# A change to a kernel

A Trainium2 kernel in raw Bass. Each change is traced through the code before it is run; then its result is given, and at the end why.

## The inputs

From the reference program:

~~~python
D_MODEL = 1024
BATCH = 1
SEQ = 256
DEPTH = 2
N_MIXERS = 2
N_HEADS = 16
HEAD_DIM = D_MODEL // N_HEADS
BLOCK_Q = 128
POOL_WINDOWS = (2, 4, 8, 16)
N_POOL_GROUPS = len(POOL_WINDOWS)
POOL_GROUP = D_MODEL // N_POOL_GROUPS
D_FF = 2816
PLE_DIM = 256
EPS = 1e-6
N_MIXERS_2 = 3
HEAD_DIM_2 = 64
N_HEADS_2 = D_MODEL // HEAD_DIM_2
D_FF_2 = 4 * D_MODEL
ROPE_THETA = 10000.0
NORM_EPS = 1e-6
NEG_INF = -1e30
NSA_KV_GROUPS = 4
NSA_CMP_LEN = 32
NSA_CMP_STRIDE = 16
NSA_CMP_HIDDEN = 4 * HEAD_DIM_2
NSA_SEL_LEN = 64
NSA_TOP_N = 16
NSA_WINDOW = 512
NSA_SEL_QBLOCK = 32
NSA_FORCE_BONUS = 1000.0
FOX_QBLOCK = 128
SWA_KV_HEADS = 2
SWA_WINDOW = 128
BAND_QBLOCK = 128
N_LAYERS_A = len(range(0, DEPTH, N_MIXERS_2))
N_LAYERS_B = len(range(1, DEPTH, N_MIXERS_2))
N_LAYERS_C = len(range(2, DEPTH, N_MIXERS_2))
_drawn_inputs = setup_inputs
def setup_inputs(seed=0):
    out = dict(first_inputs(seed))
    for name, value in second_inputs(seed + 1).items():
        if name != "x":
            out[name + "_2"] = value
    return out
def setup_inputs(seed=0):
    import zlib
    import numpy as np
    out = dict(_drawn_inputs(seed))
    spreads = {}
    factors = {'q_norm': 4.208, 'k_norm': 4.619, 'norm_ple': 5.321}
    for name, (base, spread) in spreads.items():
        noise = np.random.default_rng([zlib.crc32(name.encode()), seed]).standard_normal(out[name].shape)
        drawn = base * np.exp(spread * noise) if base else spread * noise
        out[name] = jnp.asarray(drawn.astype(out[name].dtype))
    for name, factor in factors.items():
        out[name] = (out[name] * factor).astype(out[name].dtype)
    return out
~~~

## The kernel

This version passes the check below. Parts that the changes do not touch are left out, as marked.

~~~python
from contextlib import ExitStack
import numpy as np
import concourse.bass as bass
from concourse import mybir
P = 128
TOKENS, DM = 256, 1024
TT = TOKENS // P
KC = DM // P
HEADS, DH = 16, 64
PAIRS = HEADS // 2
SLOT_HEAD = (0, 2, 1, 3)
PAIRED_HALVES = [(0, False), (2, True), (3, True), (1, False), (2, False), (0, True), (3, False), (1, True)]
GROUPS = 4
HG = HEADS // GROUPS
PLE = 256
D_FF, D_MLP = 2816, 4096
# ... lines 17 to 25 stand in the diff
NCMP = (TOKENS - CMP_LEN) // CMP_STRIDE + 1
NWIN = GROUPS * NCMP
WINP = 64
CPAD = 32
CMP_HID = 256
EPS = 1e-6
QSCALE = DH ** -0.5
NEG = -1e30
UNIT = 2048
RAW, RING = 3, 6
MLP_TURN, MLP_TURNS = 6, 2
FFN_U = 3 * FFN_BLOCKS
MLP_U = 2 * MLP_BLOCKS
STAGES = [
    ("ffn", FFN_U), ("stick", 16), ("ffn", FFN_U), ("ple", 5),
    ("ffn", FFN_U), ("pool", 6), ("ffn", FFN_U), ("ple", 5),
    ("nsa", 19), ("mlp", MLP_U), ("fox", 17), ("mlp", MLP_U),
]
CONST = {}
_at = 0
for _name, _n in [("ident", P), ("after_neg", P), ("ones_neg", 1), ("ones", 1),
                  ("mask", 2 * P), ("cmp_mask", TT * CPAD),
                  ("cmp_valid", TT), ("head_block", HG), ("pick", HEADS)]:
    CONST[_name] = (_at, _n)
    _at += _n
NCONST = _at
COLS = {}
_at = 0
for _name, _n in [("gains", 12 * KC), ("post_gains", 4 * KC), ("pool_scale", KC), ("q_gain", 1), ("k_gain", 1), ("cmp_pos", 2 * CMP_LEN // 2),
                  ("cmp_w2", 2 * 2 * DH), ("b_f", 1)]:
    COLS[_name] = (_at, _n)
    _at += _n
NCOLS = _at
QKV = 0
QT, KT = 6144, 8192
SQUARES = 4096
ACT_AT = 10240
NSA_EXP, NSA_TURNED = 0, 1536
NSA_WIN = 3072
NSA_K, NSA_V = NSA_WIN, NSA_WIN + 960
NSA_DUP = 9216
TABLE = 4992
GATES = 5888
CMP_K = 5984
NSA_KV = 9216
NARENA = 11264
NSA_TABLE = {"cos": (0, TOKENS), "sin": (TOKENS, TOKENS), "swap": (2 * TOKENS, P), "dup": (2 * TOKENS + P, 2 * P)}
NTABLE = 2 * TOKENS + 3 * P
NSA_ROUND = [("slc", 0), ("win", 0), ("cmp", None), ("slc", 1), ("win", 1)]
NSA_JOBS = 4 * len(NSA_ROUND)
def nsa_job(n):
    i, thread = divmod(n, 2)
    br, pair = NSA_ROUND[i % len(NSA_ROUND)]
    return thread, 2 * (i // len(NSA_ROUND)) + thread, br, pair
POST = ("nsa", "fox", "mlp")
class Signal:
    def __init__(self, nc, ctx, name, free=0):
        self.sem = ctx.enter_context(nc.semaphore(name))
        self.free = free
        self.seen = {}
    def due(self, who, step=1, turn=None):
        v = self.seen.get(who, 0 if who == "pe" else self.free) + step
        self.seen[who] = v
        if turn is not None:
            v = v + turn.i * turn.each[self]
        return self.sem, v
class Turn:
    def __init__(self, i, each, units):
        self.i, self.each, self.units = i, each, units
def network_kernel(nc, stream, x_in, consts_in, cols_in, p_in, count_in, table_in, out):
    f32, f32r = mybir.dt.float32, mybir.dt.float32r
    ALU, ACT, AX = mybir.AluOpType, mybir.ActivationFunctionType, mybir.AxisListType
    stages = STAGES
    starts, units_total = [], 0
    norm_of, norms_total = [], 0
    for kind, n in stages:
        starts.append(units_total)
        units_total += n
        norm_of.append(norms_total)
        norms_total += 1
    ctx = ExitStack()
    with ctx:
        def sb(name, cols, dt=f32):
            return ctx.enter_context(nc.sbuf_tensor(name, [P, cols], dt))
# ... lines 110 to 120 stand in the diff
        sil = sb("sil", TT * 512)
        spare = sb("spare", 512)
        def hid_of(s):
            hi, lo = HID_MOVE.get(s, (0, 0))
            return hid[:, hi:HID + hi], hid[:, HID + P + lo:2 * HID + P + lo]
        def hT_of(s):
            hi, lo = H_MOVE.get(s, (0, 0))
            return hT[:, hi:KC * TOKENS + hi], hT[:, KC * TOKENS + lo:2 * KC * TOKENS + lo]
        hid_hi, hid_lo = hid_of(None)
        hT_hi, hT_lo = hT_of(None)
        R = spare[:, 0:TOKENS]
        ROOTS = [spare[:, tok * P:(tok + 1) * P] for tok in range(TT)]
        ps = ctx.enter_context(nc.psum_tensor("ps", [P, 8 * 512], f32))
        def bank(b, a=0, n=512):
            return ps[:, b * 512 + a:b * 512 + a + n]
        def at(off, n):
            return arena[:, off:off + n]
        def f(ap):
            return ap.bitcast(f32)
        NST = [(at(0, 1024), at(3584, 512)), (at(ACT_AT, 1024), at(KT + 512, 512))]
        LOGS = sil[:, 0:1024], spare[:, 0:512]
        LOGW = [(at(2048, 1024), at(3072, 512)), (at(QT, 1024), at(KT, 512)),
                (at(1024, 1024), at(QT + 1024, 512)), (at(KT + 1024, 1024), at(QT + 1536, 512))]
        STICK_BANKS = {3: (1, 0), 4: (6, 7), 5: (6, 7)}
        STICK_HEADS = (6, 3, 6, 3)
        def table(name, a=0, n=None):
            o, m = NSA_TABLE[name]
            return at(TABLE + o + a, m - a if n is None else n)
        QS = [sil[:, 0:512], sil[:, 512:1024]]
        GATES_T, HIDC = at(NSA_TURNED + 768, TOKENS), at(NSA_WIN + 256, 2 * CMP_HID)
        HIDK, HIDV = at(NSA_WIN + 768, 256), at(ACT_AT, 1024)
        CMP_V = at(NSA_WIN + 896, 1024)
        IDENT_M = spare[:, 256:320].bitcast(mybir.dt.bfloat16)
        MASK_M = spare[:, 320:384].bitcast(mybir.dt.bfloat16)
        def exps(n):
            o = NSA_EXP + n % 2 * 768
            return at(o, 512), at(o + 512, 256)
        def turned_of(n):
            o = NSA_TURNED + n % 2 * 768
            return at(o, 512), at(o + 512, 256)
        def two_banks(b):
            return ps[:, b * 512:(b + 2) * 512].rearrange("p (r x) -> p r x", r=2)
        def cmp_turned(thread):
            return at(NSA_WIN + thread * 256, 256)
        def pair_of_chunks(tensor, q):
            return tensor[:, q // 2 * 4 * TOKENS:(q // 2 + 1) * 4 * TOKENS].rearrange("p (a b t) -> p a b t", a=2, b=2)[:, :, q % 2]
        LOGF, LOG1P = at(ACT_AT, TOKENS), at(ACT_AT + TOKENS, TOKENS)
        MINUS_C = spare[:, TOKENS:2 * TOKENS]
        FORGET, PICK = hid_hi[:, 512:512 + TOKENS], hid_hi[:, 768:768 + HEADS]
        HEADS_1 = at(2048, 512)
        def K(name, a=0, n=None):
            o, m = CONST[name]
            return const[:, o + a:o + a + (m - a if n is None else n)]
        def C(name, a=0, n=None):
            o, m = COLS[name]
            return cols[:, o + a:o + a + (m - a if n is None else n)]
        def xs(c, n=1):
            return X[:, c * TOKENS:(c + n) * TOKENS]
        def chunk(t, c, n=1):
            return t[:, c * TOKENS:(c + n) * TOKENS]
        def pool_u(hid, h, half, tok, a, n):
            return hid[:, tok * 512 + a:tok * 512 + a + n] if half == 0 else h[:, DM + tok * 512 + a:DM + tok * 512 + a + n]
        def pooled_chunk(hid, h, g, c, n=1):
            return chunk(h, 2 * g + c, n) if g < 2 else chunk(hid, 2 * (g - 2) + c, n)
        def heads_chunk(hid, h, k, n=1):
            return chunk(hid if k < 2 else h, k, n)
        def out_bank(b):
            return bank(4 + b)
        def out_of(kind, b):
            return bank(0) if kind == "nsa" and b == 3 else out_bank(b)
        def turned_bank(c):
            return bank((4, 6, 2, 3)[c // 2], c % 2 * TOKENS, TOKENS)
        def rows_of_out(b):
            return at(b % 2 * DM + b // 2 * 512, 512)
        def lhs(t, c, tok):
            return t[:, c * TOKENS + tok * P:c * TOKENS + (tok + 1) * P]
        def unit_cols(t, u, a, n):
            s = (u % RING) * UNIT
            return t[:, s + a:s + a + n]
        ident = K("ident")
# ... lines 201 to 207 left out
        def S(name, free=0):
# ... lines 209 to 214 left out
        x_ready, normed, squares_ready = S("x_ready"), S("normed"), S("squares_ready")
# ... lines 216 to 219 left out
        hT_full, hT_hi_done, hT_ready = S("hT_full"), S("hT_hi_done"), S("hT_ready")
# ... lines 221 to 280 left out
        def _(pe):
# ... lines 282 to 284 left out
            def three(dst, a_hi, a_lo, b_hi, b_lo, start, stop, begun=None):
                mm = nc.tensor.matmul(dst, a_hi, b_hi, start=start, stop=False, skip_group_check=True)
                if begun:
                    mm.then_inc(begun.sem, 1)
                nc.tensor.matmul(dst, a_hi, b_lo, start=False, stop=False, skip_group_check=True)
                return nc.tensor.matmul(dst, a_lo, b_hi, start=False, stop=stop, skip_group_check=True)
            def columns(us, fresh=False, mid={}, own=None, before={}):
                per = KC // len(us)
                b0 = 2 * (blocks_done[me] % 3)
                banks = (b0, b0 + 1) if own is None else own
# ... lines 295 to 299 left out
                for k in range(KC):
# ... lines 301 to 308 left out
                    for tok in range(TT):
                        if k == 0 and tok in before:
                            pe.wait_ge(*before[tok])
                        mm = three(bank(banks[tok]), lhs(hT_hi, k, tok), lhs(hT_lo, k, tok), unit_cols(w_hi, u, a, 512),
                                   unit_cols(w_lo, u, a, 512), k == 0, k == KC - 1)
# ... lines 314 to 317 left out
            def tile3(dst, u, a, b_hi, b_lo, start, stop):
                return three(dst, unit_cols(w_hi, u, a, P), unit_cols(w_lo, u, a, P), b_hi, b_lo, start, stop)
            def half(b0, m):
                return bank(b0 + m // 2, (m % 2) * TOKENS, TOKENS)
            def up(us, b0, tiles, full, fresh, t=None, mid={}, h=(hT_hi, hT_lo)):
                per = KC // len(us)
                for k in range(KC):
# ... lines 325 to 331 left out
                    for m in range(tiles):
                        mm = tile3(half(b0, m), u, ((k % per) * tiles + m) * P, chunk(h[0], k), chunk(h[1], k),
# ... lines 334 to 338 left out
            def project(u):
                pe.wait_ge(*hT_ready.due(me, GROUPS))
                for k in range(KC):
                    for m in range(KC):
                        v = u + 2 * (k // 4) + m // 4
                        if m % 4 == 0 and k % 4 == 0:
                            unit_ready(v)
                        mm = tile3(half(4, m), v, ((k % 4) * 4 + m % 4) * P, chunk(hT_hi, k), chunk(hT_lo, k),
                                   k == 0 and m % 2 == 0, k == KC - 1)
                        if (k, m) in ((3, 3), (3, KC - 1), (KC - 1, 4), (KC - 1, KC - 1)):
                            mm.then_inc(unit_used.sem, 1)
                        elif k == KC - 1 and m % 2 == 1:
                            mm.then_inc(acc_full.sem, 1)
            def project_rows(u, k, hi, lo, mid={}, banks=range(4)):
                for b in banks:
                    if b in mid:
                        mid[b]()
                    v, tok = u + 2 * (k // 4) + b // 2, b % 2
                    if k % 4 == 0 and tok == 0:
                        unit_ready(v)
                    a = k % 4 * 512
                    mm = three(out_bank(b), hi[:, tok * P:(tok + 1) * P], lo[:, tok * P:(tok + 1) * P], unit_cols(w_hi, v, a, 512),
                               unit_cols(w_lo, v, a, 512), k == 0, k == KC - 1, unit_used if (k, b) == (KC - 1, 3) else None)
                    if (k, b) in ((3, 1), (3, 3), (KC - 1, 3)):
                        mm.then_inc(unit_used.sem, 1)
                    elif k == KC - 1:
                        mm.then_inc(acc_full.sem, 1)
            def turn_rows():
                for tok, copied in enumerate((copied_act, copied_dve)):
                    pe.wait_ge(*rows_copied.due(me))
                    pe.wait_ge(*copied.due(me))
                    for c in range(KC):
                        mm = nc.tensor.matmul(turned_bank(c)[:, tok * P:(tok + 1) * P], at(tok * DM + c * P, P), ROOTS[tok],
                                              start=True, stop=True, skip_group_check=True)
                        if tok == 1 and c % 2 == 1:
                            mm.then_inc(turned.sem, 1)
            def rstd_reads(s):
                return norm_of[s] + 1 - sum(kind in ("stick", "pool", "ffn") for kind, _ in stages[:s])
            def spread(b):
                pe.wait_ge(*rstd_ready.due(me))
                for tok in range(TT):
                    mm = nc.tensor.matmul(bank(b, TOKENS + tok * P, P), rstd[:, tok:tok + 1].broadcast_to((P, P)), ident, start=True, stop=True, skip_group_check=True)
                mm.then_inc(rstd_full.sem, 1)
            def sums(s):
                if s:
                    pe.wait_ge(x_ready.sem, KC * s)
                else:
                    pe.wait_ge(const_in.sem, 16)
                squares_ready.due(me, 4)
                pe.wait_ge(*squares_added.due(me))
                for tok in range(TT):
                    mm = nc.tensor.matmul(bank(7, tok * P, P), at(SQUARES + tok * P, P), K("ones").broadcast_to((P, P)), start=tok == 0, stop=True, skip_group_check=True)
                mm.then_inc(sums_full.sem, 1)
            def down(s, u, h, first, last, t=None, mid={}):
                high, rest = hid_of(s)
                unit_ready(u, t)
                pe.wait_ge(*hid_split.due(me, turn=t))
                for b in range(4):
                    if b in mid:
                        mid[b]()
                    for c in range(HC):
                        for m in (2 * b, 2 * b + 1):
                            mm = tile3(half(4, m), u, c * DM + m * P, chunk(high, h + c), chunk(rest, h + c),
                                       first and c == 0 and m % 2 == 0, last and c == HC - 1)
                    if b == 3:
                        mm.then_inc(unit_used.sem, 1)
                    elif last:
                        mm.then_inc(acc_full.sem, 1)
            def down_tiles(u, h, banks, first=False, last=False):
                for b in banks:
                    for c in range(HC):
                        mm = three(out_bank(b), lhs(hid_hi, h + c, b % 2), lhs(hid_lo, h + c, b % 2), unit_cols(w_hi, u, c * DM + b // 2 * 512, 512),
                                   unit_cols(w_lo, u, c * DM + b // 2 * 512, 512), first and c == 0, last and c == HC - 1)
                    if last and b < 3:
                        mm.then_inc(acc_full.sem, 1)
                    elif b == 3:
                        mm.then_inc(unit_used.sem, 1)
            def down_rows(u, h, first, t=None):
                unit_ready(u, t)
                pe.wait_ge(*hid_split.due(me, turn=t))
                down_tiles(u, h, range(4), first)
            def down_rows_last(u, h):
                for i in range(2):
                    unit_ready(u + i)
                    pe.wait_ge(*hid_split.due(me))
                    down_tiles(u + i, h[i], (0, 2), last=i == 1)
# ... lines 425 to 430 stand in the diff
                            mid[k]()
                        u, a = us[k // 4], k % 4 * 512
                        if s == 0 and u < 3:
                            if k % 4 == 3:
                                unit_ready(u)
                            else:
                                pe.wait_ge(*piece_lo.due(me))
                        elif k % 4 == 0:
                            unit_ready(u, t)
# ... lines 440 to 446 stand in the diff
                        if k % 4 == 3:
                            mm.then_inc(unit_used.sem, 1)
                def turn(j, t=None):
                    pe.wait_ge(*rows_ready.due(me, turn=t))
                    for c in range(HC):
                        for tok in range(TT):
                            mm = nc.tensor.transpose(bank(2 * (j % 2), c * TOKENS + tok * P, P), at(ACT_AT + tok * 256 + c * P, P), ident)
                    mm.then_inc(rows_turned.sem, 1)
                def one(j, u, t=None, mid={}, in_down={}):
                    up_rows([u, u + 1], 2 * (j % 2), j == 0, t, mid)
                    if j:
                        down(s, u + 2, 0, j == 1, False, t, in_down)
                one(0, u0, mid={6: lambda: sums(s)} if s else {})
                rstd_ready.due(me)
                one(1, u0 + 2, mid={4: lambda: turn(0)} if s else {1: lambda: sums(s), 6: lambda: turn(0)})
                u = u0 + 5
                with pe.Fori(0, 4) as i:
                    t = Turn(i, {hid_split: 2, rows_ready: 2}, 6)
                    for b in range(2):
                        one(2 + b, u + 3 * b, t, {1: lambda: turn(1 + b, t)})
                hid_split.due(me, 2 * 3)
                rows_ready.due(me, 2 * 3)
                u += 24
                one(FFN_BLOCKS - 1, u, mid={1: lambda: turn(FFN_BLOCKS - 2)}, in_down={2: lambda: turn(FFN_BLOCKS - 1)})
                down(s, u + 3, HC, False, True)
            def mlp(s, u0):
                h = hT_of(s)
                for k in range(KC):
                    if k == 0:
                        unit_ready(u0 + 1)
                    pe.wait_ge(*hT_ready.due(me))
                    for j in range(2):
                        for m in range(2):
                            mm = tile3(half(j, m), u0 + j, (2 * k + m) * P, chunk(h[0], k), chunk(h[1], k), k == 0 and m == 0, k == KC - 1)
                        if k == KC - 1:
                            mm.then_inc(unit_used.sem, 1)
                sums(s)
                up([u0 + 2], 2, 2, None, False, mid={3: lambda: spread(7)}, h=h)
                down_rows(u0 + 3, 0, True)
                u = u0 + 4
                with pe.Fori(0, MLP_TURNS) as i:
                    t = Turn(i, {hid_split: MLP_TURN}, 2 * MLP_TURN)
                    for b in range(MLP_TURN):
                        up([u + 2 * b], b % 3, 2, None, False, t, h=h)
                        down_rows(u + 2 * b + 1, (b + 1) % 2 * HC, False, t)
                hid_split.due(me, MLP_TURN * (MLP_TURNS - 1))
                u += 2 * MLP_TURN * MLP_TURNS
                up([u], 0, 2, None, False, h=h)
                down_rows(u + 1, HC, False)
                down_rows_last(u + 2, (0, HC))
            def columns_t(us, fresh=False, mid={}):
                b0 = 2 * (blocks_done[me] % 3)
                blocks_done[me] += 1
                for tok in range(TT):
                    pe.wait_ge(*proj_free[tok].due(me))
                up(us, b0, 4, proj_full, fresh, None, mid)
            def head(off, h, a=0, n=TOKENS):
                r = DH * (h % 2)
                return arena[r:r + DH, off + (h // 2) * TOKENS + a:off + (h // 2) * TOKENS + a + n]
            def A(b0, h, a, n):
                return ps[:, b0 * 512 + h * 256 + a:b0 * 512 + h * 256 + a + n]
            def stick(s, u0):
                def transpose_half(off, b):
                    pe.wait_ge(*qn_ready.due(me))
                    for p in range(PAIRS // 2):
                        for tok in range(TT):
                            mm = nc.tensor.transpose(bank(b + p // 2, (p % 2) * TOKENS + tok * P, P), at(off + tok * 512 + p * P, P), ident)
                        if p % 2 == 1:
                            mm.then_inc(qk_full.sem, 1)
                def scores(g):
                    if g:
                        pe.wait_ge(z_used.sem, g)
                    pe.wait_ge(tr_act.sem, 2 * (g // 2 + 1))
                    pe.wait_ge(tr_dve.sem, 2 * (g // 2 + 1))
                    for s, later in PAIRED_HALVES:
                        h = HG * g + SLOT_HEAD[s]
                        if later:
                            if s == 0:
                                pe.wait_ge(*odd_done.due(me))
                            mm = nc.tensor.matmul(bank(5, s * P, P), head(KT, h, P, P), head(QT, h, P, P), start=True, stop=True)
# ... lines 527 to 561 left out
                def output(ks, ms):
                    for k in ks:
                        pe.wait_ge(hT_ready.sem, heads_before + k // 2 + 1)
                        for m in ms:
# ... lines 566 to 568 left out
                            mm = tile3(half(4, m), v, ((k % 4) * 4 + m % 4) * P, chunk(hT_hi, k), chunk(hT_lo, k),
# ... lines 570 to 615 left out
            def fox(s, u0):
                heads_before = hT_ready.seen[me] + KC
                def unit(i, mid={}):
# ... lines 619 to 628 left out
                    for k in range(KC):
                        if k in mid:
                            mid[k]()
                        for m in range(2):
                            if i % 3 < 2:
                                mm = tile3(half(b, m), u, (2 * k + m) * P, chunk(hT_hi, k), chunk(hT_lo, k), k == 0 and m == 0, k == KC - 1)
                            else:
                                mm = three(half(b, m), lhs(hT_hi, k, m), lhs(hT_lo, k, m), unit_cols(w_hi, u, k * 256, 256),
                                           unit_cols(w_lo, u, k * 256, 256), k == 0 and m == 0, k == KC - 1)
                    mm.then_inc(unit_used.sem, 1)
                def logits_and_first():
                    for k in range(KC):
# ... lines 641 to 643 left out
                        mm = tile3(half(0, 0), u0, k * P, chunk(hT_hi, k), chunk(hT_lo, k), k == 0, k == KC - 1)
                        if k == KC - 1:
                            mm.then_inc(unit_used.sem, 1)
                        for m in range(2):
                            mm = tile3(half(1, m), u0 + 1, (2 * k + m) * P, chunk(hT_hi, k), chunk(hT_lo, k), k == 0 and m == 0, k == KC - 1)
# ... lines 649 to 703 left out
                def output(u):
# ... lines 705 to 710 left out
                    def tiles(k, mid={}, banks=range(4)):
                        if k % 2 == 0:
                            pe.wait_ge(hT_ready.sem, heads_before + k // 2 + 1)
                        project_rows(u, k, heads_chunk(hid_hi, hT_hi, k), heads_chunk(hid_lo, hT_lo, k), mid, banks)
# ... lines 715 to 741 left out
            def nsa(s, u0):
# ... lines 743 to 749 left out
                def unit(i, b, mid={}):
                    u = u0 + i
                    unit_ready(u)
                    for k in range(KC):
                        if k in mid:
                            mid[k]()
                        for m in range(2):
                            mm = tile3(half(b, m), u, (2 * k + m) * P, chunk(hT_hi, k), chunk(hT_lo, k), k == 0 and m == 0, k == KC - 1)
                    mm.then_inc(unit_used.sem, 1)
                def values(i, b, mid={}):
                    u = u0 + i
                    unit_ready(u)
                    for k in range(KC):
                        if k in mid:
                            mid[k]()
                        for m in range(2):
                            mm = three(half(b, m), lhs(hT_hi, k, m), lhs(hT_lo, k, m), unit_cols(w_hi, u, k * 256, 256),
                                       unit_cols(w_lo, u, k * 256, 256), k == 0 and m == 0, k == KC - 1)
                    mm.then_inc(unit_used.sem, 1)
                def compress_weights(i, b, kv, mid={}):
                    pe.wait_ge(*win_ready.due(me))
                    for j in range(CMP_LEN // 2):
# ... lines 772 to 777 left out
                        mm = three(bank(b, 0, CMP_HID)[0:WINP], hid_hi[:, w:w + WINP], hid_lo[:, w:w + WINP], unit_cols(w_hi, u, a, CMP_HID),
                                   unit_cols(w_lo, u, a, CMP_HID), j == 0, j == CMP_LEN // 2 - 1)
# ... lines 780 to 885 left out
                def piece(k, b):
# ... lines 887 to 892 left out
                    mm = three(out_of("nsa", b), lhs(hT_hi, k, tok), lhs(hT_lo, k, tok), unit_cols(w_hi, v, k % 4 * 512, 512), unit_cols(w_lo, v, k % 4 * 512, 512),
# ... lines 894 to 908 left out
                for k in range(KC):
# ... lines 910 to 914 left out
                    for j in range(2):
                        for m in range(2):
                            mm = tile3(half(j, m), u0 + j, (2 * k + m) * P, chunk(hT_hi, k), chunk(hT_lo, k), k == 0 and m == 0, k == KC - 1)
# ... lines 918 to 922 left out
                for k in range(KC):
                    mm = tile3(half(6, 0), u0 + 4, k * P, chunk(hT_hi, k), chunk(hT_lo, k), k == 0, k == KC - 1)
# ... lines 925 to 970 left out
            def pool(s, u0):
# ... lines 972 to 979 left out
                for c in range(KC):
# ... lines 981 to 983 left out
                    for tt in range(TT):
                        rhs = unit_cols(w_hi, ub, (tt * 4 + c // 2) * TOKENS, TOKENS)
                        dst = bank(c // 2, (c % 2) * TOKENS, TOKENS)
                        nc.tensor.matmul(dst, pool_u(hid_hi, hT_hi, c // 4, tt, c % 4 * P, P), rhs, start=tt == 0, stop=False, skip_group_check=True)
                        mm = nc.tensor.matmul(dst, pool_u(hid_lo, hT_lo, c // 4, tt, c % 4 * P, P), rhs, start=False, stop=tt == 1, skip_group_check=True)
# ... lines 989 to 994 left out
                for g in range(4):
                    pe.wait_ge(*hT_ready.due(me))
                    for m in (2 * g, 2 * g + 1):
                        for c in range(2):
                            mm = tile3(half(4, m), ug, (g * 2 + c) * 256 + (m % 2) * P, pooled_chunk(hid_hi, hT_hi, g, c), pooled_chunk(hid_lo, hT_lo, g, c),
# ... lines 1000 to 1018 left out
        def _(act):
            me = "act"
            def split_to(n, t=None):
                n = min(n, units_total)
                while split[me] < n:
# ... lines 1024 to 1030 left out
                    nc.scalar.activation(unit_cols(w_hi, u, 0, UNIT), raw[:, r * UNIT:(r + 1) * UNIT], ACT.Copy).then_inc(hi_done.sem, 1)
# ... lines 1032 to 1034 left out
            def piece_high(k):
                r, a = divmod(k, 4)
                act.wait_ge((raw_in[r] if a == 3 else piece_in[k]).sem, 16)
                ins = nc.scalar.activation(unit_cols(w_hi, r, a * 512, 512), raw[:, r * UNIT + a * 512:r * UNIT + (a + 1) * 512], ACT.Copy)
# ... lines 1039 to 1043 left out
            def prepare(s):
                if s and stages[s - 1][0] == "ple":
                    act.wait_ge(unit_used.sem, starts[s] - 1)
                for b in range(4):
                    for c in (2 * b, 2 * b + 1):
# ... lines 1049 to 1053 left out
                        nc.scalar.activation(chunk(hT_of(s)[0], c), xs(c), ACT.Copy, scale=C("gains", s * KC + c, 1)).then_inc(hT_hi_done.sem, 1)
# ... lines 1055 to 1070 left out
            def ffn(s, u0):
                act.wait_ge(rstd_ready.sem, norm_of[s] + 1)
                def one(j, u, t=None):
                    more = t.i * t.units if t else 0
                    b0 = 2 * (j % 2)
# ... lines 1076 to 1080 left out
                    nc.scalar.activation(sil[:, 0:256], bank(b0, 0, 256), ACT.Silu, scale=rstd[:, 0:1]).then_inc(silu_done.sem, 1)
                    act.wait_ge(unit_used.sem, u + 2 + more)
                    nc.scalar.activation(sil[:, 256:512], bank(b0 + 1, 0, 256), ACT.Silu, scale=rstd[:, 1:2]).then_inc(silu_done.sem, 1)
# ... lines 1084 to 1088 left out
                    nc.scalar.activation(chunk(hid_of(s)[0], HC if last else 0, HC), bank(b0), ACT.Copy).then_inc(hid_hi_done.sem, 1)
# ... lines 1090 to 1131 left out
            def transposed_high(n, b=None):
                act.wait_ge(*hT_full.due(me))
                nc.scalar.activation(chunk(hT_hi, 2 * n, 2), bank(6 + n % 2 if b is None else b), ACT.Copy).then_inc(hT_hi_done.sem, 1)
# ... lines 1135 to 1206 left out
            def fox(s, u0):
# ... lines 1208 to 1232 left out
                def heads_high(g):
                    if g != 1:
                        act.wait_ge(*hT_full.due(me))
                    nc.scalar.activation(heads_chunk(hid_hi, hT_hi, 2 * g, 2), HEADS_1 if g == 1 else bank(3), ACT.Copy).then_inc(hT_hi_done.sem, 1)
# ... lines 1237 to 1267 left out
            def nsa(s, u0):
# ... lines 1269 to 1307 left out
                def heads_high(q):
# ... lines 1309 to 1311 left out
                    nc.scalar.activation(pair_of_chunks(hT_hi, q), bank(7).rearrange("p (a t) -> p a t", a=2), ACT.Copy).then_inc(hT_hi_done.sem, 1)
# ... lines 1313 to 1393 left out
            def pool(s, u0):
                act.wait_ge(rstd_ready.sem, norm_of[s] + 1)
                for b in range(2):
                    b0 = 2 * (blocks_done[me] % 3)
                    blocks_done[me] += 1
                    act.wait_ge(*proj_full.due(me))
                    for tok in range(TT):
                        if b or tok:
                            act.wait_ge(unit_used.sem, u0 + 2 * b + 2)
                        nc.scalar.activation(pool_u(hid_hi, hT_hi, b, tok, 0, 512), bank(b0 + tok), ACT.Copy, scale=rstd[:, tok:tok + 1]).then_inc(u_hi_done.sem, 1)
                    if b == 0:
                        split_to(u0 + 8)
                for g in range(4):
                    act.wait_ge(*pooled.due(me))
                    nc.scalar.activation(pooled_chunk(hid_hi, hT_hi, g, 0, 2), at(2048 + g * 512, 512), ACT.Copy).then_inc(hT_hi_done.sem, 1)
# ... lines 1409 to 1439 left out
        def _(dve):
            me = "dve"
            def split_to(n, t=None):
                n = min(n, units_total)
                while split[me] < n:
# ... lines 1445 to 1448 left out
                    nc.vector.tensor_tensor(unit_cols(w_lo, u, 0, UNIT), raw[:, r * UNIT:(r + 1) * UNIT], f(unit_cols(w_hi, u, 0, UNIT)),
# ... lines 1450 to 1453 left out
            def piece_low(k):
# ... lines 1455 to 1459 left out
                ins = nc.vector.tensor_tensor(unit_cols(w_lo, r, a * 512, 512), raw[:, r * UNIT + a * 512:r * UNIT + (a + 1) * 512],
                                              f(unit_cols(w_hi, r, a * 512, 512)), ALU.subtract)
# ... lines 1462 to 1466 left out
            def low(s, first, n=2):
                for c in range(first, first + n):
                    dve.wait_ge(*hT_hi_done.due(me))
                    nc.vector.scalar_tensor_tensor(chunk(hT_of(s)[1], c), xs(c), C("gains", s * KC + c, 1), f(chunk(hT_of(s)[0], c)), ALU.mult, ALU.subtract).then_inc(hT_ready.sem, 1)
# ... lines 1471 to 1491 left out
            def ffn(s, u0):
                def one(j, u, t=None):
                    b0 = 2 * (j % 2)
# ... lines 1495 to 1498 left out
                    for tok in range(TT):
                        dve.wait_ge(*silu_done.due(me, turn=t))
                        ins = nc.vector.scalar_tensor_tensor(at(ACT_AT + tok * 256, 256), bank(b0 + tok, 256, 256), rstd[:, tok:tok + 1],
# ... lines 1502 to 1507 left out
                    nc.vector.tensor_tensor(chunk(hid_of(s)[1], h, HC), bank(b0), f(chunk(hid_of(s)[0], h, HC)), ALU.subtract).then_inc(hid_split.sem, 1)
# ... lines 1509 to 1620 left out
            def evacuate_t(dsts, done, scale=None):
                b0 = 2 * (blocks_done[me] % 3)
                blocks_done[me] += 1
                dve.wait_ge(*proj_full.due(me))
                times_rstd(dsts[0], bank(b0), scale).then_inc(proj_free[0].sem, 1)
                dve.wait_ge(unit_used.sem, done)
                times_rstd(dsts[1], bank(b0 + 1), scale).then_inc(proj_free[1].sem, 1)
            def transposed_low(g, b=None):
                dve.wait_ge(*hT_hi_done.due(me))
                nc.vector.tensor_tensor(chunk(hT_lo, 2 * g, 2), bank(6 + g % 2 if b is None else b), f(chunk(hT_hi, 2 * g, 2)), ALU.subtract).then_inc(hT_ready.sem, 1)
# ... lines 1631 to 1700 left out
            def A(b0, h, a, n):
                return ps[:, b0 * 512 + h * 256 + a:b0 * 512 + h * 256 + a + n]
            def slots(ap):
                return ap.rearrange("p (pair odd) -> p odd pair", odd=2).unsqueeze(3)
            def fox(s, u0):
# ... lines 1706 to 1727 left out
                def heads_low(g):
                    dve.wait_ge(*hT_hi_done.due(me))
                    nc.vector.tensor_tensor(heads_chunk(hid_lo, hT_lo, 2 * g, 2), HEADS_1 if g == 1 else bank(3), f(heads_chunk(hid_hi, hT_hi, 2 * g, 2)), ALU.subtract).then_inc(hT_ready.sem, 1)
# ... lines 1731 to 1778 left out
            def nsa(s, u0):
# ... lines 1780 to 1852 left out
                def heads_low(q):
                    dve.wait_ge(*hT_hi_done.due(me))
                    nc.vector.tensor_tensor(pair_of_chunks(hT_lo, q), bank(7).rearrange("p (a t) -> p a t", a=2), f(pair_of_chunks(hT_hi, q)), ALU.subtract).then_inc(hT_ready.sem, 1)
# ... lines 1856 to 1995 left out
            def pool(s, u0):
# ... lines 1997 to 1999 left out
                for b in range(2):
                    b0 = 2 * (blocks_done[me] % 3)
                    blocks_done[me] += 1
                    for tok in range(TT):
                        dve.wait_ge(*u_hi_done.due(me))
                        nc.vector.scalar_tensor_tensor(pool_u(hid_lo, hT_lo, b, tok, 0, 512), bank(b0 + tok), rstd[:, tok:tok + 1],
                                                       f(pool_u(hid_hi, hT_hi, b, tok, 0, 512)), ALU.mult, ALU.subtract).then_inc(proj_free[tok].sem, 1)
                    if b == 0:
                        split_to(u0 + 8)
                def pooled_low(g):
                    dve.wait_ge(*hT_hi_done.due(me))
                    nc.vector.tensor_tensor(pooled_chunk(hid_lo, hT_lo, g, 0, 2), at(2048 + g * 512, 512), f(pooled_chunk(hid_hi, hT_hi, g, 0, 2)),
# ... lines 2012 to 2288 left out
~~~

## The check

Each version is built for the chip and then run in the instruction-level simulator with its race detector on. The run must end, and the outputs must be finite and agree with the reference within bounds. A version can fail by a data race, a semaphore race, a deadlock, NaN or inf, wrong values, a read of memory that it has not written, or a refusal by the build. The simulator fills memory that was never written with NaN and refuses most reads of bytes that still belong to an earlier tile.

## Change 1, to the kernel above

~~~diff
--- before.py
+++ after.py
@@ -17,9 +17,10 @@
 FFN_BLOCKS = D_FF // 256
 MLP_BLOCKS = D_MLP // 256
 HID = 4 * 256
+HID_ROOM, H_ROOM = 40, 72
 MOVE = 16
-HID_MOVE = {0: (16, 16), 2: (0, 4), 4: (4, 4), 6: (8, 8)}
-H_MOVE = {9: (16, 16), 11: (0, 4)}
+HID_MOVE = {0: (8, 8), 2: (24, 24), 4: (32, 32), 6: (40, 40)}
+H_MOVE = {0: (8, 8), 4: (32, 32), 9: (8, 8), 11: (72, 72)}
 HC = 2
 WINDOWS = (2, 4, 8, 16)
 CMP_LEN, CMP_STRIDE = 32, 16
@@ -110,11 +111,10 @@
         cols = sb("cols", NCOLS)
         stat = sb("stat", 160)
         sb("before_hid", 16)
-        hid = sb("hid", 2 * HID + P + MOVE, f32r)
+        hid = sb("hid", 2 * HID + P + HID_ROOM, f32r)
         const = sb("const", NCONST)
-        sb("before_w", 24)
         w_hi, w_lo = sb("w_hi", RING * UNIT, f32r), sb("w_lo", RING * UNIT, f32r)
-        hT = sb("hT", 2 * KC * TOKENS + MOVE, f32r)
+        hT = sb("hT", 2 * KC * TOKENS + H_ROOM, f32r)
         raw = sb("raw", RAW * UNIT)
         X = sb("X", KC * TOKENS)
         arena = sb("arena", NARENA)
@@ -425,6 +425,7 @@
                 down_tiles(u, h[0], (1, 3))
                 down_tiles(u + 1, h[1], (1, 3), last=True)
             def ffn(s, u0):
+                h = hT_of(s)
                 def up_rows(us, b0, fresh, t, mid):
                     for k in range(KC):
                         if k in mid:
@@ -440,7 +441,7 @@
                         if fresh:
                             pe.wait_ge(*hT_ready.due(me))
                         for tok in range(TT):
-                            mm = three(bank(b0 + tok), lhs(hT_hi, k, tok), lhs(hT_lo, k, tok), unit_cols(w_hi, u, a, 512), unit_cols(w_lo, u, a, 512),
+                            mm = three(bank(b0 + tok), lhs(h[0], k, tok), lhs(h[1], k, tok), unit_cols(w_hi, u, a, 512), unit_cols(w_lo, u, a, 512),
                                        k == 0, k == KC - 1)
                             if (k, tok) == (KC - 1, 0):
                                 mm.then_inc(gu_full.sem, 1)
~~~

### Trace

1. The hunks, in order.
 - Constants: `HID_ROOM, H_ROOM = 40, 72`. `HID_MOVE` becomes 8, 24, 32, 40 for stages 0, 2, 4, 6. `H_MOVE` becomes 8, 32, 8, 72 for stages 0, 4, 9, 11, where only 9 and 11 had entries.
 - SBUF: `hid` goes from 2192 to 2216 columns, `before_w` (24) goes, `hT` goes from 4112 to 4168.
 - PE `ffn`: `h = hT_of(s)` is added.
 - PE `up_rows`: `lhs(hT_hi…)`, `lhs(hT_lo…)` become `lhs(h[0]…)`, `lhs(h[1]…)`. No semaphore, bank or unit index changes.

2. Bounds of `hid`. `hid_of` gives `hid[:, hi:HID + hi]` and `hid[:, HID + P + lo:2 * HID + P + lo]`, with HID = 1024 and P = 128.
 - Stage 0: 8..1032 and 1160..2184.
 - Stage 2: 24..1048 and 1176..2200.
 - Stage 4: 32..1056 and 1184..2208.
 - Stage 6: 40..1064 and 1192..2216.
 The last ends exactly at the tensor's 2216 columns. The high part ends at 1064, below 1192. In bounds and disjoint.

3. Bounds of `hT`. KC*TOKENS = 2048.
 - Stages 0 and 9: 8..2056 and 2056..4104.
 - Stage 4: 32..2080 and 2080..4128.
 - Stage 11: 72..2120 and 2120..4168, the exact size.
 Equal shifts keep the halves adjacent without overlap; a larger shift on the high half would have collided with the low one, and no entry has that.

4. Space is tight, so it is added up in columns: cols 427 (96+32+8+1+1+32+256+1), stat 160, before_hid 16, hid 2216, const 600 (128+128+1+1+256+64+2+4+16), w_hi and w_lo 24576, hT 4168, raw 6144, X 2048, arena 11264, sil 1024, spare 512.
 The sum is 53155 columns, 212620 bytes. The usable space by the Trainium skill's SBUF page is 224 − 16, about 208 KiB, which leaves about 200 bytes.
 Before the change the sum was 53099 columns, 212396 bytes; growth is 224 bytes. If each tensor is rounded to 32 bytes, only `cols` (1708 to 1728) grows, giving 212640. Lines 201 to 207 are left out and could allocate something small; what is printed fits. A narrow margin, but positive.

5. Does the removed `before_w` leave a dangling name? `sb("before_w", 24)` was bound to nothing. `hid` grew by 24 columns, so `w_hi` starts at the same place and `const` moves by 24 columns. All operands start at multiples of 4 bytes: the shifts are whole columns of a 4-byte dtype. Legal.

6. Who writes the moved `hT` before the PE reads it? For stage 0, ACT: `nc.scalar.activation(chunk(hT_of(s)[0], c), xs(c), ...).then_inc(hT_hi_done.sem, 1)`. DVE: `low` writes `chunk(hT_of(s)[1], c)` from `f(chunk(hT_of(s)[0], c))`, then increments `hT_ready`.
 Both already go through `hT_of(s)`. Before the change stages 0 and 4 had no entry, so the PE's fixed `hT_hi` matched. Now the PE reads `h[0]` and `h[1]`, with `pe.wait_ge(*hT_ready.due(me))` for every k under `fresh`.
 Trip k=0 of stage 4: written 32..288 and 2080..2336; `lhs(h[0], 0, 0)` reads 32..160 and `lhs(h[1], 0, 0)` reads 2080..2208. Trip k=7, tok=1: the high read is 32+1792+128..2080, inside ACT's chunk 7 (1824..2080). Same bytes.
 Later blocks (j = 1, the Fori's 2..9, and 10) reread them through the same closure `h`. A Python closure over `h` in `ffn` is bound before any call. Stages 2 and 6 have no entry: offset 0 on all three engines.

7. Is `h` shadowed? `up_rows(us, b0, fresh, t, mid)` has no parameter `h`, and its printed lines bind only `k`, `tok`, `u`, `a`, `mm`. `down(s, u, h, …)` has its own `h`, the chunk index, and gets literals 0 and HC. No mix-up.

8. Does the moved `hid` agree across engines? ACT writes `chunk(hid_of(s)[0], …)`, DVE writes `chunk(hid_of(s)[1], h, HC)` and reads `hid_of(s)[0]`, the PE reads `high, rest = hid_of(s)` in `down` after `hid_split`. Blocks alternate chunks 0..1 and 2..3 under one shift, so for stage 6 they are 40..552 and 552..1064; no new overlap between the two turns.

9. Leaving a moved `hT`: stage 0 into stick, stage 4 into pool. `prepare(s+1)` writes at offset 0 over bytes that stage s read at 8 or 32. The last `up_rows` is issued before `down(s, u + 3, HC, False, True)`, and only that last `down` increments `acc_full`. The new X chunk that `prepare` scales needs those banks.
 The Trainium skill's TensorE page states that matmuls start and complete in program order, so the `hT` reads are finished by the first `acc_full`. Closed through the data in X.

10. Entering a moved `hT`: stage 4 follows ple, where `prepare` waits only for `unit_used >= starts[s] - 1`, one unit short of the end. Can a write displaced by 32 columns hit something that the last ple unit still reads? The body of ple is left out.
 If its tail is the printed `project`, the reads remaining once bank 4 is done are those of k=7: `hT_hi` 1792..2048 and `hT_lo` 3840..4096. Prepared chunk 5, which needs bank 6, lies at 1312..1568 and 3360..3616. Chunk 6, at 1568..1824, would enter chunk 7, and it needs X chunk 6, from bank 7, the last product; high chunk 7 (1824..2080) enters old low chunk 0 only then too. No race in that form.
 If the tail reads `hid`, the shift does not matter. Any other form is unseen.

11. Stages 9 and 11 follow nsa and fox, whose results are rows. `turn_rows` waits for `rows_copied` and `copied_act`/`copied_dve` before the transposes that produce X, so the output products precede any new X chunk. High chunk 7 of stage 11 at 1864..2120 overlaps old `hT_lo` chunk 0, already dead. `mlp` reads `h = hT_of(s)` in its own loop and passes `h=h` to `up`, so 72 is followed. Fox after mlp 9 writes at offset 0 once mlp's ups precede its last downs, as in step 9.

12. Entering or leaving a moved `hid`. An ffn's first write of `hid` follows PE products of its own block, after the previous stage's PE reads in order. Pool, next after stage 4, writes `pool_u(hid_hi, …)` after `proj_full`, behind the last `down`. Columns 1024..1064 lie in the 128-column gap, of which stage 0 already used 16; no printed line keeps data there.

13. Weighing: the new PE operand is the only read that had to move, and it moved with both writers. The riskiest new access is stage 4's `prepare` at +32 behind ple, closed for the printed form by the per-bank X dependence; second is the margin of about 200 bytes. Neither becomes a fault in the printed lines. The forecast is that the version passes.

Verdict before the run: it passes the check (chance of passing: 88 in 100).

### Result

The version passed the check. It also gave the right result on a Trainium2 chip.

## Why change 1 passed

A near version failed with a data race:

~~~text
RaceCondition: Single-core race (core 0)
WRITE(hT) without proper synchronization with prior op READ(hT) which is PE instruction #4307, but this WRITE is only synchronized with PE instructions through #4298.
Prior Instruction I-2961 :  PE Matmult out=[dt.float32@ps_set+2816:[[4096, 128], [1, 256]]] in=[dt.float32r@hT_set+512:[[4168, 128], [1, 256]], dt.float32r@w_lo_set+10880:[[12288, 128], [1, 128]]] start_tensor_calc=False stop_tensor_calc=False tile_size=(128, 128) tile_position=(0, 0) 
[cut]
~~~

From that version to this one:

~~~diff
--- before.py
+++ after.py
@@ -21,5 +21,5 @@
 MOVE = 16
 HID_MOVE = {0: (8, 8), 2: (24, 24), 4: (32, 32), 6: (40, 40)}
-H_MOVE = {0: (8, 8), 2: (16, 16), 4: (32, 32), 6: (64, 64), 9: (8, 8), 11: (72, 72)}
+H_MOVE = {0: (8, 8), 4: (32, 32), 9: (8, 8), 11: (72, 72)}
 HC = 2
 WINDOWS = (2, 4, 8, 16)
~~~

The version holds because `H_MOVE` has no entry for stage 6, so `hT_of(6)` falls back to `(0, 0)`. Pool is the dangerous predecessor: in `for g in range(4)` it finishes outputs m = 2g and 2g+1 from only two chunks, so bank 4 is complete before `hT` chunk 2 is read. Unshifted, `prepare(6)` puts chunk 1 at 256..512, clear of chunk 2 at 512..768. Chunk 2 is rewritten only once its X chunk exists, which needs the g = 1 products in bank 5.

The near version had `6: (64, 64)`, putting chunk 1 at 320..576. It also had `2: (16, 16)`, which the repair drops too and which the message does not concern. The message's read fits pool's `tile3(half(4, m), ug, (g * 2 + c) * 256 + (m % 2) * P, ...)` with g = 1, m = 3, c = 0: PSUM 2816 is `half(4, 3)`, `hT`+512 is chunk 2, and `w_lo` 10880 = 10240 + 640. It is the third product of that `three`. The last bank 4 product comes 9 matmuls earlier, and 4307 − 9 = 4298, the point the write was synchronized to. The writer is cut from the message; it is likely ACT's high write of chunk 1. The rule comes from the code's addresses and waits plus the message: X readiness per bank protects only the `hT` chunks that the PE has finished reading by the bank's last product.

The trace in hindsight. The forecast was right. Step 6 records the deciding fact, "Stages 2 and 6 have no entry: offset 0", but treats it as agreement between engines only. Steps 9 to 11 use the right mechanism, X readiness per bank against shifted chunks, on stages 0, 4, 9 and 11; none walks pool into stage 6, where outputs finish group by group. Step 8 holds one false sentence, that blocks alternate between chunks 0..1 and 2..3: ACT writes at `HC if last else 0` and `one` calls `down` with 0, so only the last block uses chunks 2..3. The bounds it gives still hold, so the verdict is unaffected. The space sum recounts to 53155 columns and 212620 bytes. Steps 4, 10, 11 and 12 leaned on left-out lines: other allocations, the ple tail, the nsa and fox bodies, and later uses of the `hid` gap. The pass settles that the build has room and that the simulator finds no race at those transitions.

To carry over. When a buffer is shifted for one stage, compare each shifted chunk with what the preceding stage still reads at the moment that chunk's own wait is met, especially where that stage completes outputs group by group instead of after the whole contraction.
